# A change to a kernel

A Trainium2 kernel in raw Bass. Each change is traced through the code before it is run; then its result is given, and at the end why.

## The inputs

From the reference program:

~~~python
D_MODEL = 1024
BATCH = 1
SEQ = 256
DEPTH = 1
CHUNK = 64
D_MIX = D_MODEL
D_SSM = D_MIX // 2
SSM_GROUP = 16
N_SSM_GROUPS = D_SSM // SSM_GROUP
SSM_STATE = 64
D_ATT = D_MIX - D_SSM
HEAD_DIM = 64
N_HEADS = D_ATT // HEAD_DIM
Q_BLOCK = 128
N_EXPERTS = 64
TOP_K = 8
N_EXPERT_GROUPS = 8
TOPK_GROUPS = 4
D_EXPERT = 256
D_SHARED = 256
ROUTED_SCALE = 2.5
TOKEN_BLOCK = 128
EPS = 1e-6
DT_MIN = 1e-3
DT_MAX = 1e-1
LAMBDA_RE_MAX = -1e-4
kernel_name = "hymba_s5_stickbreak_moe_block"
_drawn_inputs = setup_inputs
def setup_inputs(seed: int = 0) -> dict:
    key = jax.random.key(seed)
    ks = jax.random.split(key, 32)
    f32 = jnp.float32
    L, G, P, H = DEPTH, N_SSM_GROUPS, SSM_STATE, SSM_GROUP
    nrm = lambda k, shape, s: jax.random.normal(k, shape, f32) * s
    gain = lambda k, shape: 1.0 + 0.01 * jax.random.normal(k, shape, f32)
    d_in = D_SSM + 3 * D_ATT
    return {
        "x": jax.random.normal(ks[0], (BATCH, SEQ, D_MODEL), f32),
        "g_mix": gain(ks[1], (L, D_MODEL)),
        "w_in": nrm(ks[2], (L, D_MODEL, d_in), D_MODEL ** -0.5),
        "lam_re": -0.5 + 0.01 * jax.random.normal(ks[3], (L, G, P), f32),
        "lam_im": jnp.pi * jnp.arange(P, dtype=f32)[None, None, :]
                  + 0.01 * jax.random.normal(ks[4], (L, G, P), f32),
        "b_re": nrm(ks[5], (L, G, P, H), (2.0 * H) ** -0.5),
        "b_im": nrm(ks[6], (L, G, P, H), (2.0 * H) ** -0.5),
        "c_re": nrm(ks[7], (L, G, H, P), (2.0 * P) ** -0.5),
        "c_im": nrm(ks[8], (L, G, H, P), (2.0 * P) ** -0.5),
        "d_skip": jax.random.normal(ks[9], (L, D_SSM), f32),
        "log_step": jax.random.uniform(ks[10], (L, G), f32, math.log(DT_MIN), math.log(DT_MAX)),
        "w_glu": nrm(ks[11], (L, D_SSM, D_SSM), D_SSM ** -0.5),
        "b_glu": nrm(ks[12], (L, D_SSM), 0.01),
        "g_q": gain(ks[13], (L, HEAD_DIM)),
        "g_k": gain(ks[14], (L, HEAD_DIM)),
        "g_out_ssm": gain(ks[15], (L, D_SSM)),
        "g_out_att": gain(ks[16], (L, D_ATT)),
        "w_out": nrm(ks[17], (L, D_MIX, D_MODEL), D_MIX ** -0.5),
        "g_ffn": gain(ks[18], (L, D_MODEL)),
        "w_router": nrm(ks[19], (L, D_MODEL, N_EXPERTS), D_MODEL ** -0.5),
        "router_bias": nrm(ks[20], (L, N_EXPERTS), 0.01),
        "e_w1": nrm(ks[21], (L, N_EXPERTS, D_MODEL, D_EXPERT), D_MODEL ** -0.5),
        "e_w3": nrm(ks[22], (L, N_EXPERTS, D_MODEL, D_EXPERT), D_MODEL ** -0.5),
        "e_w2": nrm(ks[23], (L, N_EXPERTS, D_EXPERT, D_MODEL), D_EXPERT ** -0.5),
        "s_w1": nrm(ks[24], (L, D_MODEL, D_SHARED), D_MODEL ** -0.5),
        "s_w3": nrm(ks[25], (L, D_MODEL, D_SHARED), D_MODEL ** -0.5),
        "s_w2": nrm(ks[26], (L, D_SHARED, D_MODEL), D_SHARED ** -0.5),
    }
def setup_inputs(seed=0):
    import zlib
    import numpy as np
    out = dict(_drawn_inputs(seed))
    spreads = {}
    factors = {}
    for name, (base, spread) in spreads.items():
        noise = np.random.default_rng([zlib.crc32(name.encode()), seed]).standard_normal(out[name].shape)
        drawn = base * np.exp(spread * noise) if base else spread * noise
        out[name] = __import__('jax').numpy.asarray(drawn.astype(out[name].dtype))
    for name, factor in factors.items():
        out[name] = (out[name] * factor).astype(out[name].dtype)
    return out
~~~

## The kernel

This version passes the check below. Parts that the changes do not touch are left out, as marked.

~~~python
from contextlib import ExitStack
import numpy as np
import concourse.bass as bass
from concourse import mybir
FP32 = mybir.dt.float32
BF16 = mybir.dt.bfloat16
I32 = mybir.dt.int32
ALU = mybir.AluOpType
ACT = mybir.ActivationFunctionType
AX = mybir.AxisListType
D = 1024
T = 256
DS = 512
KT = D // 128
# ... lines 15 to 19 left out
E, TOPK, NG, GE, TOPG = 64, 8, 8, 8, 4
F = 256
SLOTS = 32
EB = 4
# ... lines 24 to 30 left out
assert MAX_EXTRA % EB == 0 and MAX_EXTRA >= 2 * (T // 2 * TOPK // (SLOTS + 1)) + N_SMALL
# ... lines 32 to 35 left out
COLS = N_FIXED + RANKED
# ... lines 37 to 60 left out
ROUTED_SCALE = 2.5
# ... lines 62 to 75 left out
def build(nc, I, out):
    ctx = ExitStack()
    with ctx:
# ... lines 79 to 91 left out
        ident = sb("ident", 128)
        small = sb("small", 480)
        ps = [ctx.enter_context(nc.psum_tensor(f"bank{i}", [128, 512], FP32)) for i in range(8)]
# ... lines 95 to 163 left out
        Pm = rx(EB * SLOTS).bitcast(BF16).rearrange("p (a e s) -> p a e s", a=2, e=EB)
        PG = rx(2 * EB * SLOTS).rearrange("p (a e s) -> p a e s", a=2, e=EB)
# ... lines 166 to 189 left out
        def rooms_of(before, loads, table, home, end=None):
            if end is not None:
                again = set(sum(table is AT13 and END13[:end] or table is AT2 and END2[:end] or (), ()))
                return [loads + (times(table, s) + LOADS_BEHIND - N_FIRST + 1) if s in home else times(table, s) + (s in again)
                        for s in (END13 if table is AT13 else END2)[end]], (END13 if table is AT13 else END2)[end]
            it = 0 if before is None else before + 1
# ... lines 196 to 203 left out
        scores, biased, mask, gate_r = (two(rt(2 * E)) for _ in range(4))
        sel_repl = rt(2 * 2 * E)
        sel, repl = two(sel_repl[:, 0:2 * E]), two(sel_repl[:, 2 * E:4 * E])
        P0 = sel_repl.rearrange("p (a e s) -> p a e s", a=2, e=EB)
# ... lines 208 to 213 left out
        mask_b = rt(E).bitcast(BF16).rearrange("p (a e) -> p a e", a=2)
        tri_b = rt(64).bitcast(BF16)
        ones_b = rt(64).bitcast(BF16)
# ... lines 217 to 232 left out
        iota = sm(SLOTS)
        gate = rx(2 * COLS).rearrange("p (a e) -> p a e", a=2)
        pos = rx(2 * COLS).rearrange("p (a e) -> p a e", a=2)
        n_before, n_loads = sm(1).bitcast(I32), sm(1).bitcast(I32)
        gsum = sm(2)
        pgT = rx(5 * 128)[0:E].rearrange("p (w t) -> p w t", w=5)
# ... lines 239 to 248 left out
        tot = sorting[:, 384:384 + E]
# ... lines 250 to 253 left out
        names = """x_in nat_in params_in d_in bc_in wq_lo wq_hi wk_in wv_in wo_in glu_in last13_in last13_third_in sh_in pair_in fifth_in part_in up_part wr_in bias_in
        rsx_ready
        consts_ready masks_ready parts_copied angles_ready s5_ready zeroth ones_ready ssx_ready xC_ready xT_ready lb_ready PW_ready turns_ready
# ... lines 257 to 261 left out
        opa_done oa_added ops_done h_ready h_part ssh_ready rsh_ready hs_ready hT_done hT_act hT_dve rest_ready parts_ready lg_done scores_ready mask_ready pos_done slots_ready pgT_done pgT_evac selx_ready
        extra_done route_ready P_ready PG_ready slots_copied rx_ready cnt_done first_done dve_chain pool_chain sh_up sh_silu sh_act sh_T sh_actT acc_added
# ... lines 264 to 266 left out
        S = {n: sem(n) for n in names}
# ... lines 268 to 283 left out
        def _(sp):
            sp.dma_start(first_in[:, :], I["first"]).then_inc(S["params_in"], 16)
            wi = I["w_in"].rearrange("n p (k c) -> n p k c", k=KT)
            for n in range(KT // 2):
                ks = slice(2 * n, 2 * n + 2)
                if n == 2:
                    sp.dma_start(bc_in, I["bc"]).then_inc(S["bc_in"], 16)
                sp.dma_start(w_in[:, 0, ks], wi[0, :, ks]).then_inc(wu_in[n], 16)
# ... lines 292 to 309 left out
            sp.dma_start(sh_room, I["s_w13"][0]).then_inc(S["sh_in"], 16)
            sp.dma_start(room13[4][:, 2048:4096], w13v[EB + 1, :, 2048:4096]).then_inc(S["pair_in"], 16)
            sp.dma_start(sh2, I["s_w2"].rearrange("o (p j) n -> (o p) j n", j=2)).then_inc(S["sh_in"], 16)
# ... lines 313 to 316 left out
            def load_batch(experts_of, before):
                for p in range(NPAIR):
                    sp.wait_ge(S["up_done"], before * NPAIR + (p + 1))
                    for e in (2 * p, 2 * p + 1):
                        load13(HOME13[e], experts_of[e])
                sp.wait_ge(S["down_done"], before * 2 + 2)
# ... lines 323 to 375 left out
            sp.dma_start(bias_bc, I["router_bias"].to_broadcast([128, E])).then_inc(S["bias_in"], 16)
# ... lines 377 to 408 left out
            sp.dma_start(sh_room, I["s_w13"][1]).then_inc(S["sh_in"], 16)
# ... lines 410 to 536 left out
            with sp.Fori(N_FIRST, x_before + 1) as before:
                load_batch(listed(before * EB + (EB + PLAIN_AT - FIRST_PLAIN * EB)), before)
# ... lines 539 to 547 left out
        def _(pool):
# ... lines 549 to 553 left out
            step(nc.gpsimd.memset(ident[:, :], 0.0))
            nc.gpsimd.affine_select(out=ident[:, :], in_=ident[:, :], compare_op=ALU.not_equal, fill=1.0,
                                    base=0, pattern=[[-1, 128]], channel_multiplier=1).then_inc(S["consts_ready"], 1)
            step(nc.gpsimd.memset(negtri[:, :], -1.0))
            nc.gpsimd.affine_select(out=negtri[:, :], in_=negtri[:, :], compare_op=ALU.is_ge, fill=0.0,
                                    base=0, pattern=[[-1, 128]], channel_multiplier=1).then_inc(S["consts_ready"], 1)
            nc.gpsimd.iota(iota, pattern=[[1, SLOTS]], base=1, channel_multiplier=0,
                           allow_small_or_imprecise_dtypes=True).then_inc(S["consts_ready"], 1)
# ... lines 562 to 572 left out
            for have in (1, 2, 4):
                by = [PW[i][:, have:have + 1, :].to_broadcast([128, have, PR]) for i in range(2)]
# ... lines 575 to 580 left out
            step(nc.gpsimd.tensor_copy(decay, rho.unsqueeze(2).to_broadcast([128, PR, C])))
            nc.gpsimd.memset(decay[:, :, 0:1], 0.0).then_inc(S["turns_ready"], 1)
            pool.wait_ge(S["d_in"], 16)
            step(nc.gpsimd.tensor_tensor(Kdiag, ident[0:H, 0:H].unsqueeze(1).to_broadcast([H, G, H]),
                                         dT[0:H, :].unsqueeze(2).to_broadcast([H, G, H]), ALU.mult))
# ... lines 586 to 599 left out
            step(nc.gpsimd.memset(tri_b, 1.0))
            nc.gpsimd.affine_select(out=tri_b, in_=tri_b, compare_op=ALU.is_gt, fill=0.0, base=0,
                                    pattern=[[1, 128]], channel_multiplier=-1).then_inc(S["masks_ready"], 1)
            nc.gpsimd.memset(ones_b, 1.0).then_inc(S["masks_ready"], 1)
# ... lines 604 to 606 left out
            def count_up(t, pattern, base):
                return nc.gpsimd.iota(t, pattern=pattern, base=base, channel_multiplier=0,
# ... lines 609 to 615 left out
            count_up(wide_offs, [[0, N_WIDE], [-SLOTS, 2]], 0)
            step(nc.gpsimd.memset(unranked[0:E, :], 0.0))
            nc.gpsimd.memset(unranked[0:N_FIXED, :], -1000.0)
            nc.gpsimd.iota(e_col, pattern=[[0, 1]], base=0, channel_multiplier=1,
                           allow_small_or_imprecise_dtypes=True).then_inc(S["rx_ready"], 1)
            pool.wait_ge(S["h_ready"], 2)
            nc.gpsimd.tensor_copy(ident_b, ident[:, :]).then_inc(S["masks_ready"], 1)
        @block.tensor
        def _(pe):
            def mm(out_, lhsT, rhs, start=True, stop=True, **kw):
                return nc.tensor.matmul(out_, lhsT, rhs, start=start, stop=stop, **kw)
# ... lines 627 to 637 left out
            def project_qk(n, a, ks=range(KT)):
                for k in ks:
# ... lines 640 to 646 left out
            def project_v(a, ks=range(KT)):
                for k in ks:
# ... lines 649 to 654 left out
            pe.wait_ge(S["consts_ready"], 1)
# ... lines 656 to 658 left out
            for n in range(8):
                if n >= 4:
                    pe.wait_ge(S["E_act"], n - 3)
                for m in range(4):
                    r, i = (4 * n + m) // 2, m % 2
                    last = nc.tensor.transpose(ps[(0, 1, 6, 7)[n % 4]][:, 128 * m:128 * m + 128],
                                               Et[i][:, 128 * r:128 * r + 128], ident[:, :])
# ... lines 666 to 678 left out
            for i in range(2):
                for r in range(4):
                    last = nc.tensor.transpose(ps[i][:, 128 * r:128 * r + 128], Vs[:, 256 * r + 128 * i:256 * r + 128 * i + 128], ident[:, :])
# ... lines 682 to 699 left out
            for i, n in enumerate((0, 2, 1, 3)):
                for m in range(2):
                    for a in range(2):
                        c0 = 512 * (n // 2) + 128 * (2 * (n % 2) + m)
                        last = nc.tensor.transpose(ps[2 + i][:, 256 * m + 128 * a:256 * m + 128 * a + 128],
                                                   qk[:, a, c0:c0 + 128], ident[:, :])
# ... lines 706 to 739 left out
            def s5_output_pair(n):
# ... lines 741 to 744 left out
                for w, st in enumerate((Sr, Si)):
# ... lines 746 to 762 left out
            pe.wait_ge(S["consts_ready"], 2)
# ... lines 764 to 794 left out
            def turn_y():
                pe.wait_ge(S["y5_gelu"], 2)
                for a in range(2):
                    for q in range(4):
                        j = 2 * q + a
                        last = nc.tensor.transpose(ps[a][:, 128 * q:128 * q + 128], ygel[:, 128 * j:128 * j + 128], ident[:, :])
# ... lines 801 to 815 left out
                    pe.wait_ge(S["sso_evac"], 1)
                for k in range(4):
                    last = mm(ps[n][:, :], mixT[:, k, 128 * a:128 * a + 128],
                              w_out[:, k, 512 * hf:512 * hf + 512], k == 0, k == 3)
                last.then_inc(S["ops_done"], 1)
                if a == 0 and hf == 0:
                    sums_of_squares(sqs, 0, 2)
            def turn_h(a):
                pe.wait_ge(S["h_ready"], a + 1)
                av = acc[:, D * a:D * a + D].rearrange("p (m k) -> p k m", k=KT)
# ... lines 826 to 837 stand in the diff
                if k == KT - 1:
                    last.then_inc(S["sh_up"], 1)
            def turn_even(a):
                pe.wait_ge(S["sh_act"], a + 1)
                nc.tensor.transpose(ps[2 + a][:, 0:128], act_s[a], ident[:, :]).then_inc(S["sh_T"], 1)
            project_state(0, 0)
            project_state(0, 1)
# ... lines 845 to 877 stand in the diff
                pe.wait_ge(S["selx_ready"], 1)
                pe.wait_ge(S["pgT_evac"], 1)
                pe.wait_ge(S["rx_ready"], 1)
                for a in range(2):
                    mm(ps[4][:, RANKED * a:RANKED * a + RANKED], pgT[:, a, :], selx[0:E, :], True, False)
                    mm(ps[4][:, RANKED * a:RANKED * a + RANKED], ones_b[0:E, :], offs[0:E, :], False, True)
                    mm(ps[5][:, RANKED * a:RANKED * a + RANKED], pgT[:, 2 + a, :], selx[0:E, :])
                mm(ps[4][:, 2 * RANKED:2 * RANKED + N_SMALL], pgT[:, 4, :], selx[0:E, SMALL_AT:RANKED])
                mm(ps[5][0:1, 2 * RANKED:3 * RANKED], e_col[0:E, :], selx[0:E, :]).then_inc(S["extra_done"], 1)
            def gather_first(n):
                for k in (2 * n, 2 * n + 1):
                    o = ps[6 + n % 2][:, 256 * (k % 2):256 * (k % 2) + 256].rearrange("p (e a s) -> p a e s", e=EB, a=2)
                    for a in range(2):
                        last = mm(o[:, a], hs[:, a, k, :], P0[:, a])
                last.then_inc(S["gath_done"], 1)
            def gather_slices(n, small=False, sh=None):
                for k in (2 * n, 2 * n + 1):
                    o = ps[6 + n % 2][:, 256 * (k % 2):256 * (k % 2) + 256].rearrange("p (e a s) -> p a e s", e=EB, a=2)
                    if sh is not None:
# ... lines 897 to 903 left out
                                last = mm(ps[6 + n % 2][:, 256 * (k % 2):256 * (k % 2) + 128], parts[w][:, a, k, :], Pm[:, a],
                                          a == 0 and w == 0, a == 1 and w == 2)
                            else:
                                last = mm(o[:, a], parts[w][:, a, k, :], Pm[:, a], w == 0, w == 2)
                last.then_inc(S["gath_done"], 1)
            pe.wait_ge(S["P_ready"], 1)
            pe.wait_ge(S["hs_ready"], 2)
            gather_first(0)
            gather_first(1)
            pe.wait_ge(S["xa"], 1)
# ... lines 914 to 919 stand in the diff
                else:
                    pe.wait_ge(S["sh_actT"], 3)
                for k in ks:
                    last = mm(ps[1][:, 0:F], xTg[:, k, 128:256], sh13[:, k, :], k == 0, k == KT - 1)
                if k == KT - 1:
                    last.then_inc(S["sh_up"], 1)
            def shared_turn(a):
                pe.wait_ge(S["sh_act"], a + 3)
                nc.tensor.transpose(ps[1][:, 0:128], act_o[1][:, 0:128], ident[:, :]).then_inc(S["sh_T"], 1)
            def up(it, p, before, kind, loads=None):
                li, slots = rooms_of(before, loads, AT13, HOME13)
                w13, arrived, count = zip(*(weights13(li[2 * p + i], slots[2 * p + i]) for i in range(2)))
                for i in range(2):
                    pe.wait_ge(arrived[i], count[i])
                if isinstance(before, int) and before == 0 and p == 0:
                    pe.wait_ge(S["pair_in"], 32)
                if isinstance(before, int) and before == 0 and p == 1:
                    pe.wait_ge(S["fifth_in"], 32)
                    pe.wait_ge(S["part_in"], 16)
# ... lines 939 to 944 stand in the diff
                        e = 2 * p + i
                        if kind == "small":
                            rows, bank = slice(32 * e, 32 * e + 32), ps[0]
                        else:
                            rows, bank = slice(64 * i, 64 * i + 64), ps[p]
                        last = mm(bank[rows, :], xTg[:, k, 32 * e:32 * e + 32] if kind == "small" else xTg[:, k, 64 * e:64 * e + 64],
                                  w13[i][:, k, :], k == 0, k == KT - 1)
                    if before is None and p == 0 and k == KT // 2 - 1:
                        last.then_inc(S["up_part"], 1)
                last.then_inc(S["up_done"], 1)
            def up_all(it, before, loads=None, end=None):
                li, slots = rooms_of(before, loads, AT13, HOME13, end)
# ... lines 957 to 972 left out
            def turn(it, p, by=1):
                pe.wait_ge(S["act_ready"], it * NPAIR + (p + 1))
                av = act_o[p].rearrange("p (m j) -> p j m", j=2)
                for j in range(2):
                    last = nc.tensor.transpose(ps[p][:, 128 * j:128 * j + 128], av[:, j, :], ident[:, :])
                last.then_inc(S["t_done"], by)
            def down(it, a, before, kind, loads=None, end=None):
                li, slots = rooms_of(before, loads, AT2, HOME2, end)
# ... lines 981 to 985 left out
                for hf in range(2):
                    for j in range(2):
                        for e in range(EB):
                            if kind == "small":
                                t = actT[0][:, j, 32 * e:32 * e + 32]
                            else:
                                c0 = 64 * (e % 2) + SLOTS * a
                                t = actT[e // 2][:, j, c0:c0 + SLOTS]
# ... lines 994 to 996 left out
            def turn_slots(it, kind):
                pe.wait_ge(S["PG_ready"], it + 1)
                for a in range(2):
                    nc.tensor.transpose(ps[6 + a][:, 0:128], PG[:, a], ident[:, :]).then_inc(S["gt_done"], 1)
# ... lines 1001 to 1012 left out
            def down_and_combine_last(it, before, loads):
# ... lines 1014 to 1036 left out
            def batch(before, kind="plain", was="plain", then="plain", shared=False, loads=None, end=None, sh=None, next_sh=None):
                it = 0 if before is None else before + 1
# ... lines 1039 to 1041 left out
                if kind == "small":
                    combine(before, was, shared)
                    turn_slots(it, kind)
                    up_all(it, before, loads, end)
                else:
                    up(it, 0, before, kind, loads)
                    combine(before, was, shared)
                    turn_slots(it, kind)
                    up(it, 1, before, kind, loads)
                if kind != "small":
                    turn(it, 0)
                if sh is not None:
# ... lines 1054 to 1057 left out
                if then is not None:
                    pe.wait_ge(S["P_ready"], it + 2)
# ... lines 1060 to 1063 left out
                elif sh is None:
                    turn(it, 0, 2)
                if then is not None:
                    pe.wait_ge(S["xa"], it * 2 + 3)
                    gather_slices(2, small, next_sh)
                    pe.wait_ge(S["xd"], it * 2 + 3)
                    gather_slices(3, small, next_sh)
                if sh is not None:
                    shared_turn(sh)
                if then is None:
                    pe.wait_ge(S["acc_added"], before * 4 + 4)
                    down_and_combine_last(it, before, loads)
                    return
                for a in range(1 if kind == "small" else 2):
# ... lines 1078 to 1084 stand in the diff
                list_items()
                turn_slots(0, "plain")
                up(0, 1, None, "plain")
                turn(0, 0)
                pe.wait_ge(S["gm_act"], 1)
                pe.wait_ge(S["gm_dve"], 1)
                pe.wait_ge(S["P_ready"], 2)
                pe.wait_ge(S["parts_ready"], 1)
                gather_slices(0)
                gather_slices(1)
                turn(0, 1)
                pe.wait_ge(S["route_ready"], 1)
                pe.wait_ge(S["sh_actT"], 2)
                down(0, 0, None, "plain")
                pe.wait_ge(S["xa"], 3)
                gather_slices(2)
# ... lines 1101 to 1107 stand in the diff
                      FIRST_BATCHES[it + 1] if it + 1 < N_FIRST else "plain", sh=beside(it), next_sh=beside(it + 1))
            x_before = pe.value_load(n_before[0:1, :], min_val=N_NORMAL - 2, max_val=N_NORMAL - 2 + MAX_FULL)
            x_loads = pe.value_load(n_loads[0:1, :], min_val=N_NORMAL - 2 - LOADS_BEHIND,
                                    max_val=N_NORMAL - 2 - LOADS_BEHIND + MAX_FULL)
            with pe.Fori(N_FIRST - 1, x_before) as before:
                batch(before, loads=before - LOADS_BEHIND)
            batch(x_before, then="small", loads=x_loads)
            batch(x_before + 1, "small", then="small", shared=True, loads=x_loads + 1, end=0)
            batch(x_before + 2, "small", "small", None, loads=x_loads + 1, end=1)
        @block.scalar
        def _(act):
            def copy(out_, in_, scale=1.0):
                return nc.scalar.activation(out_, in_, ACT.Copy, scale=scale)
# ... lines 1121 to 1124 left out
            def scale_x(n):
                act.wait_ge(xT_in[n], 16)
                for k in (2 * n, 2 * n + 1):
                    copy(hnC[:, k, :], xT[:, k, :], scale=g_mix[:, k:k + 1]).then_inc(S["xC_ready"], 1)
# ... lines 1129 to 1139 left out
            for k in range(KT):
                copy(chunked(hnT[:, k, :]), hnC[:, k, :].rearrange("p (a q c) -> p a q c", a=2, q=4)).then_inc(S["xT_ready"], 1)
            act.wait_ge(S["s5_ready"], 1)
            act.wait_ge(S["ones_ready"], 1)
            copy(EtV[0][:, :, L - 1, :], Bbar[0])
            copy(EtV[1][:, :, L - 1, :], Bbar[1]).then_inc(S["zeroth"], 1)
            copy(GmV[0][:, :, 0, :], Ct[0])
            copy(GmV[1][:, :, 0, :], Ct[1], scale=-1.0).then_inc(S["zeroth"], 1)
            copy(Tm, ones_col.to_broadcast([128, G * 128]), scale=0.0).then_inc(S["zeroth"], 1)
            for i, (arrived, rows, square) in enumerate((("x_in", acc, reg_b), ("nat_in", x_nat, x_nat))):
# ... lines 1150 to 1167 left out
            for j in range(4):
                last = copy(rsx4[:, j:j + 1], tok_t[:, j:j + 1], scale=tok_y[:, j:j + 1])
            last.then_inc(S["rsx_ready"], 1)
            act.wait_ge(S["rsx_ready"], 1)
            def evac_u(a):
                act.wait_ge(S["u_done"], a + 1)
                copy(uvv[:, a], ps[a][:, :].rearrange("p (g h) -> p g h", g=G), scale=rsx[:, a:a + 1]).then_inc(S["u_evac"], 1)
            evac_u(0)
            evac_u(1)
            def evac_qk(n):
                for a in range(2):
# ... lines 1179 to 1181 left out
                    copy(qk[:, a, 512 * n:512 * n + 512], bank[:, :], scale=rs_nat[:, a:a + 1]).then_inc(S["qk_evac"], 1)
            def evac_v(a):
                act.wait_ge(S["v_done"], a + 1)
                copy(v[:, a, :], ps[6 + a][:, :], scale=rs_nat[:, a:a + 1]).then_inc(S["v_evac"], 1)
            evac_qk(0)
            for n in range(8):
                act.wait_ge(S["E_done"], n + 1)
                copy(Em[:, 512 * n:512 * n + 512], ps[(0, 1, 6, 7)[n % 4]][:, :]).then_inc(S["E_act"], 1)
            act.wait_ge(S["U_ready"], 1)
            for b in range(2):
                act.wait_ge(S["V_done"], b + 1)
                copy(Vs[:, 512 * b:512 * b + 512], ps[b][:, :]).then_inc(S["V_act"], 1)
            evac_qk(1)
            for half in range(2):
                act.wait_ge(S["K_done"], half + 1)
                for m in range(4):
                    copy(Kv[:, 2 * m + half:G:8, :],
                         ps[2 + 2 * half][32 * m:32 * m + H, :].rearrange("p (n x) -> p n x", n=4)).then_inc(S["K_evac"], 1)
            act.wait_ge(S["gq_ready"], 1)
            for i, n in enumerate((0, 2, 1, 3)):
# ... lines 1202 to 1204 left out
                copy(t[:, m:m + 2, :], ps[2 + i][:, :].rearrange("p (m t) -> p m t", m=2), scale=g).then_inc(S["qkT_act"], 1)
# ... lines 1206 to 1216 left out
            def evac_pv(m):
# ... lines 1218 to 1220 left out
                copy(mixT[:, 4 + m, :].rearrange("p (a q c) -> p a q c", a=2, q=4), src, scale=g_oa[:, m:m + 1]).then_inc(S["pv_act"], 1)
# ... lines 1222 to 1241 left out
            copy(mixV[:, 0], ps[0][:, :].rearrange("p (q m c) -> p q m c", q=4, m=4)).then_inc(S["yT_act"], 1)
# ... lines 1243 to 1246 left out
            def scale_h(a):
                act.wait_ge(S["rsh_ready"], a + 1)
                copy(hs[:, a], acc[:, D * a:D * a + D].rearrange("p (m k) -> p k m", k=KT), scale=rsh[:, a:a + 1]).then_inc(S["hs_ready"], 1)
            for a in range(2):
# ... lines 1251 to 1254 left out
                for k in range(4, KT):
                    last = copy(hT[:, k, 128 * a:128 * a + 128], ps[3 + 2 * a][:, 128 * (k - 4):128 * (k - 4) + 128],
                                scale=g_ffn[:, k:k + 1])
                last.then_inc(S["hT_act"], 1)
# ... lines 1259 to 1261 left out
            act.wait_ge(S["lg_done"], 2)
            for a in range(2):
                last = nc.scalar.activation(scores[:, a], ps[7][:, E * a:E * a + E], ACT.Sigmoid, scale=rsh[:, a:a + 1])
            last.then_inc(S["scores_ready"], 1)
            scale_h(1)
            act.wait_ge(S["hs_ready"], 2)
            copy(parts[0], hs).then_inc(S["parts_copied"], 1)
            def shared_silu(a):
                act.wait_ge(S["sh_up"], a + 3)
                nc.scalar.activation(silu_o[1][:, 0:128], ps[1][:, 0:128], ACT.Silu).then_inc(S["sh_silu"], 1)
# ... lines 1272 to 1280 stand in the diff
                for k in (4 * n, 4 * n + 1):
                    last = copy(xTg[:, k, 0:w], ps[6][:, 256 * (k % 2):256 * (k % 2) + w], scale=g_ffn[:, k:k + 1])
                last.then_inc(S["xa"], 1)
            def silu(it, p, by=1):
                act.wait_ge(S["up_done"], it * NPAIR + (p + by))
                nc.scalar.activation(silu_o[p], ps[p][:, 0:256], ACT.Silu).then_inc(S["silu_done"], by)
            def turned(it, p, by=1):
                act.wait_ge(S["t_done"], it * NPAIR + (p + 1))
                copy(actT[p], ps[p][:, 0:256].rearrange("p (j s) -> p j s", j=2)).then_inc(S["actT_ready"], by)
            def y_out(it, a, by=1):
                act.wait_ge(S["down_done"], it * 2 + (a + 1))
                copy(y_s[:, a, 0:512], ps[y_bank(a)][:, :]).then_inc(S["y_act"], by)
            for n in range(4):
                act.wait_ge(S["gath_done"], n + 1)
# ... lines 1295 to 1300 stand in the diff
                act.wait_ge(S["gt_done"], it * 2 + 1)
                copy(PT[:, 0, :], ps[6][:, 0:128]).then_inc(S["gm_act"], 1)
            def batch(it, kind="plain", then="plain", sh=None, next_sh=None):
                by = 2 if kind == "small" else 1
                if kind == "small":
                    slots_out(it)
                    silu(it, 0, by)
                else:
                    silu(it, 0)
                    slots_out(it)
                    silu(it, 1)
                if kind != "small" or sh is not None or then is None:
                    turned(it, 0, by)
                if sh is not None:
                    shared_silu(sh)
                if then is not None:
# ... lines 1317 to 1319 left out
                elif sh is None and then is not None:
                    turned(it, 0, by)
                if then is not None:
                    gathered(it + 1, 1, then == "small", next_sh)
                if sh is not None:
                    act.wait_ge(S["sh_T"], sh + 3)
                    copy(actT_s[sh][:, 1, :], ps[1][:, 0:128]).then_inc(S["sh_actT"], 1)
                if then is None:
                    for n, (c0, c1) in enumerate(LAST_COLUMNS):
                        act.wait_ge(S["down_done"], it * 2 + (n + 1))
                        copy(y_s[:, 0, c0:c1], ps[n % 2][:, 0:c1 - c0]).then_inc(S["y_act"], 1)
# ... lines 1331 to 1335 left out
            for a in range(2):
                act.wait_ge(S["sh_T"], a + 1)
                copy(actT_s[a][:, 0, :], ps[2 + a][:, 0:128]).then_inc(S["sh_actT"], 1)
# ... lines 1339 to 1359 left out
        def _(dve):
# ... lines 1361 to 1365 left out
            def tt(out_, a, b, op):
                return nc.vector.tensor_tensor(out_, a, b, op)
            def ts(out_, a, s1, op0, s2=None, op1=ALU.bypass):
                return nc.vector.tensor_scalar(out_, a, s1, s2, op0, op1)
            def stt(out_, a, s1, b, op0, op1):
                return nc.vector.scalar_tensor_tensor(out=out_, in0=a, scalar=s1, in1=b, op0=op0, op1=op1)
            def rsqrt_of_mean(ss, w, count):
                m, y, t = nm[:, 0:w], ny[:, 0:w], nt[:, 0:w]
                step(ts(m, ss, 1.0 / count, ALU.mult, EPS, ALU.add))
                ts(nh[:, 0:w], m, -0.5, ALU.mult)
                step(ts(y.bitcast(I32), m.bitcast(I32), -0.5, ALU.mult, RSQRT_MAGIC, ALU.add))
                for _ in range(3):
                    step(tt(t, y, y, ALU.mult))
                    step(tt(t, t, nh[:, 0:w], ALU.mult))
                    step(stt(y, t, 1.5, y, ALU.add, ALU.mult))
# ... lines 1381 to 1395 left out
            step(ts(lr, lam_re, -1e-4, ALU.min))
            dve.wait_ge(S["exps_ready"], 1)
            step(tt(mag, lr, ls, ALU.mult))
            ts(rho, mag, float(L), ALU.mult).then_inc(S["angles_ready"], 1)
            step(tt(th, li, ls, ALU.mult))
            step(ts(th2[:, PR:2 * PR], th, float(L), ALU.mult))
            step(ts(turns, th2, 1.0 / TWO_PI, ALU.mult, ROUND_MAGIC, ALU.add))
            step(ts(turns, turns, ROUND_MAGIC, ALU.subtract))
            for part in two_pi_parts():
                step(stt(th2, turns, -part, th2, ALU.mult, ALU.add))
            ts(th2, th2, PI_DOWN, ALU.min, -PI_DOWN, ALU.max).then_inc(S["angles_ready"], 1)
            dve.wait_ge(S["exps_ready"], 2)
            step(tt(cos2, cos2, cos2, ALU.mult))
            step(ts(cos2, cos2, -2.0, ALU.mult, 1.0, ALU.add))
# ... lines 1410 to 1412 left out
            ts(t1, lbr, -1.0, ALU.add)
# ... lines 1414 to 1425 left out
            def over_h(w):
                return w.unsqueeze(2).to_broadcast([128, PR, H])
# ... lines 1428 to 1432 left out
            def products(outs, mats, powers, j0, negative, late=None):
                count = L - 1 if outs is EtV else L
                def over(w):
                    return w.unsqueeze(1).to_broadcast([128, count, PR, H])
                m = [over(w) for w in mats]
                w = [x.unsqueeze(3).to_broadcast([128, count, PR, H]) for x in powers]
# ... lines 1439 to 1444 left out
                if outs is GmV:
# ... lines 1446 to 1448 left out
                if late is not None:
                    late()
                step(tt(tmp, m[1], w[0], ALU.mult))
                if negative:
                    return stt(of[1], of[1], -1.0, flat, ALU.mult, ALU.subtract)
# ... lines 1454 to 1464 left out
            for have in (1, 2, 4, 8, 16):
                by = [rot[i][:, have:have + 1, :].to_broadcast([128, have, PR]) for i in range(2)]
# ... lines 1467 to 1469 left out
            ts(gq, gq, float(DH) ** -0.5, ALU.mult).then_inc(S["gq_ready"], 1)
            def norm_heads(n):
# ... lines 1472 to 1478 left out
                for a in range(2):
                    q3 = qk[:, a, 512 * n:512 * n + 512].rearrange("p (h d) -> p h d", d=DH)
                    tt(q3, q3, y[:, 8 * a:8 * a + 8].unsqueeze(2).to_broadcast([128, 8, DH]), ALU.mult).then_inc(S["qk_normed"], 1)
# ... lines 1482 to 1518 left out
            def clamp(h):
# ... lines 1520 to 1522 left out
                ts(attE[h % 2], ps[2 + h % 4][:, 0:384], 80.0, ALU.min).then_inc(S["zc_ready"], 1)
# ... lines 1524 to 1551 left out
            def add_projection(a, hf, bank, col):
                part = acc[:, D * a + 512 * hf:D * a + 512 * hf + 512]
                return stt(part, bank[:, :], rso[:, col + a:col + a + 1], part, ALU.mult, ALU.add)
# ... lines 1555 to 1570 left out
            for m in range(4):
                ts(mixT[:, m, :], mixT[:, m, :], g_os[:, m:m + 1], ALU.mult).then_inc(S["ys_ready"], 1)
# ... lines 1573 to 1583 left out
            def turn_copy(a, k):
                return ts(hT[:, k, 128 * a:128 * a + 128], ps[2 + 2 * a][:, 128 * k:128 * k + 128], g_ffn[:, k:k + 1], ALU.mult)
            def turned_h(a):
# ... lines 1587 to 1589 left out
                last.then_inc(S["hT_dve"], 1)
            def start_root(a):
                dve.wait_ge(S["ssh_ready"], a + 1)
                m = nm[:, 0:1]
                step(ts(m, ssx[:, a:a + 1], 1.0 / D, ALU.mult, EPS, ALU.add))
                ts(root_h, m, -0.5, ALU.mult)
                step(ts(root.bitcast(I32), m.bitcast(I32), -0.5, ALU.mult, RSQRT_MAGIC, ALU.add))
            def half_step():
                step(stt(root_t, root, root, root_h, ALU.mult, ALU.mult))
            def full_step(a=None):
                if a is None:
                    step(stt(root, root_t, 1.5, root, ALU.add, ALU.mult))
                else:
                    stt(rsh[:, a:a + 1], root_t, 1.5, root, ALU.add, ALU.mult).then_inc(S["rsh_ready"], 1)
# ... lines 1604 to 1627 left out
            step(tt(biased, scores, bias_bc.unsqueeze(1).to_broadcast([128, 2, E]), ALU.add))
# ... lines 1629 to 1633 left out
            gi = gs.unsqueeze(3).to_broadcast([128, 2, NG, NG])
            gj = gs.unsqueeze(2).to_broadcast([128, 2, NG, NG])
            tt(gt_c, gj, gi, ALU.is_gt)
            step(tt(eq_c, gj, gi, ALU.is_equal))
            dve.wait_ge(S["masks_ready"], 3)
            step(tt(eq_c, eq_c, lower.unsqueeze(1).to_broadcast([128, 2, NG, NG]), ALU.mult))
            step(tt(gt_c, gt_c, eq_c, ALU.add))
            step(nc.vector.tensor_reduce(rk1, gt_c, AX.X, ALU.add))
            step(ts(lim, rk1, TOPG - 0.5, ALU.subtract, -LIMIT, ALU.mult))
            b4 = biased.rearrange("p a (g x) -> p a g x", g=NG)
            s4 = sel.rearrange("p a (g x) -> p a g x", g=NG)
            step(tt(s4, b4, lim.unsqueeze(3).to_broadcast([128, 2, NG, GE]), ALU.min))
            for a in range(2):
                step(nc.vector.max(top8[:, a, :], sel[:, a, :]))
                step(nc.vector.match_replace(out=repl[:, a, :], in_to_replace=top8[:, a, :], in_values=sel[:, a, :], imm_value=BIG))
            tt(mask_b, repl, sel, ALU.not_equal).then_inc(S["mask_ready"], 1)
# ... lines 1650 to 1661 stand in the diff
                dve.wait_ge(S["slots_copied"], g)
                for a in range(2):
                    last = tt(Pm[:, a], iota.unsqueeze(1).to_broadcast([128, EB, SLOTS]),
                              pos_b[:, a].unsqueeze(2).to_broadcast([128, EB, SLOTS]), ALU.is_equal)
                last.then_inc(S["P_ready"], 1)
            def place_gates(g):
                dve.wait_ge(S["P_ready"], g + 1)
# ... lines 1669 to 1680 stand in the diff
                step(nc.vector.tensor_copy(cnt2[c, :], ps[4][c, 0:2]))
                tt(most[c, :], cnt2[c, 0:1], cnt2[c, 1:2], ALU.max)
                step(tt(cnt[c, :], cnt2[c, 0:1], cnt2[c, 1:2], ALU.add))
                row = ps[4][c, E:2 * E]
                ts(beats, row, cnt[c, :], ALU.is_gt)
                ts(over32[c, :], cnt[c, :], float(SLOTS), ALU.is_gt)
                step(stt(ties, row, cnt[c, :], tri_b[c, 0:E], ALU.is_equal, ALU.mult))
                step(tt(beats, beats, ties, ALU.add))
                step(nc.vector.tensor_reduce(rank[c, :], beats[:, N_FIXED:E], AX.X, ALU.add))
                step(tt(rank[c, :], rank[c, :], unranked[c, :], ALU.add))
                ts(wide[c, :], rank[c, :], N_WIDE - 0.5, ALU.is_lt)
                step(ts(lone[c, :], rank[c, :], N_WIDE + N_PLAIN - 0.5, ALU.is_gt))
                step(stt(wide[c, :], rank[c, :], -0.5, wide[c, :], ALU.is_gt, ALU.mult))
                step(tt(lone[c, :], lone[c, :], over32[c, :], ALU.mult))
                ts(depth0[c, :], wide[c, :], 1.0, ALU.add)
                step(stt(more[c, :], most[c, :], float(SLOTS), wide[c, :], ALU.is_gt, ALU.mult))
                step(tt(depth0[c, :], depth0[c, :], lone[c, :], ALU.subtract))
                step(tt(more[c, :], lone[c, :], more[c, :], ALU.subtract))
                for full in range(SLOTS, T // 2, SLOTS):
                    step(stt(more[c, :], most[c, :], float(full), more[c, :], ALU.is_gt, ALU.add))
                nc.vector.tensor_copy(more_b[c, :], more[c, :]).then_inc(S["cnt_done"], 1)
                ts(selx[c, :], iota_rank[c, :], rank[c, :], ALU.is_equal)
                step(ts(lone[c, :], lone[c, :], -1.0, ALU.mult, 1.0, ALU.add))
            def choose_items():
                dve.wait_ge(S["first_done"], 1)
                nc.vector.tensor_copy(first[c, :], ps[5][c, 508:509])
                step(ts(n_full, ps[5][:, 509:510], 1.0 / EB, ALU.mult, 0.5 - 0.5 / EB, ALU.add))
                step(ts(n_full, n_full, ROUND_MAGIC, ALU.add))
                step(ts(n_full, n_full, ROUND_MAGIC, ALU.subtract))
                ts(n_before, n_full, float(N_NORMAL - 2), ALU.add)
                ts(n_loads, n_full, float(N_NORMAL - 2 - LOADS_BEHIND), ALU.add)
                ts(selx[c, SMALL_AT:RANKED], selx[c, SMALL_AT:RANKED], lone[c, :], ALU.mult)
                step(ts(depth[c, :], iota_x[c, :], first[c, :], ALU.subtract))
                extra = selx[c, EXTRA_AT:SMALL_AT]
                step(ts(extra, depth[c, :], more[c, :], ALU.is_lt))
                step(stt(extra, depth[c, :], 0.0, extra, ALU.is_ge, ALU.mult))
                nc.vector.memset(offs[c, :], 0.0)
                step(ts(depth[c, :], depth[c, :], depth0[c, :], ALU.add, -float(SLOTS), ALU.mult))
                tt(offs[c, 0:PLAIN_AT], wide_offs[c, :], selx[c, 0:PLAIN_AT], ALU.mult)
                tt(offs[c, EXTRA_AT:SMALL_AT], depth[c, :], extra, ALU.mult).then_inc(S["selx_ready"], 1)
            def take_list():
                dve.wait_ge(S["extra_done"], 1)
                n = RANKED
                step(nc.vector.tensor_copy(pos[:, :, N_FIXED:COLS], ps[4][:, 0:2 * n].rearrange("p (a k) -> p a k", a=2)))
                nc.vector.tensor_copy(pos[:, 1, N_FIXED + SMALL_AT:COLS], ps[4][:, 2 * n:2 * n + N_SMALL])
                nc.vector.tensor_copy(gate[:, :, N_FIXED:COLS], ps[5][:, 0:2 * n].rearrange("p (a k) -> p a k", a=2))
                nc.vector.tensor_copy(experts[0:1, :], ps[5][0:1, 2 * n:3 * n]).then_inc(S["route_ready"], 1)
            def gathered(g, n, small=False, sh=None):
                dve.wait_ge(S["gath_done"], g * 4 + (2 * n + 2))
                w = 128 if small and sh is None else 256
                for k in (4 * n + 2, 4 * n + 3):
                    last = ts(xTg[:, k, 0:w], ps[7][:, 256 * (k % 2):256 * (k % 2) + w], g_ffn[:, k:k + 1], ALU.mult)
                last.then_inc(S["xd"], 1)
            def shared_activate(a):
# ... lines 1735 to 1740 stand in the diff
            for a in range(2):
                dve.wait_ge(S["sh_silu"], a + 1)
                stt(act_s[a], ps[2 + a][:, 128:256], rsh[:, a:a + 1], silu_s[a], ALU.mult, ALU.mult).then_inc(S["sh_act"], 1)
            rank_experts()
            dve.wait_ge(S["parts_copied"], 1)
            dve.wait_ge(S["gath_done"], 4)
            tt(rest, hs, parts[0], ALU.subtract).then_inc(S["rest_ready"], 1)
            choose_items()
            dve.wait_ge(S["parts_copied"], 2)
            dve.wait_ge(S["rest_ready"], 1)
# ... lines 1751 to 1760 left out
            def add_batch(it, added, order=(0, 1, 2, 3)):
                if added is not None:
                    dve.wait_ge(S["acc_added"], added)
                for n, c in enumerate(order):
# ... lines 1765 to 1767 left out
            def batch(before, kind="plain", then="plain", at=None, sh=None, next_sh=None):
                it = 0 if before is None else before + 1
# ... lines 1770 to 1772 left out
                if isinstance(before, int) and before == 0:
                    add_batch(before, None)
                else:
                    add_batch(before, before * 4)
                slots_out(it)
                if then is not None:
# ... lines 1779 to 1784 left out
                if sh is not None:
                    shared_activate(sh)
                if then is not None:
                    gathered(it + 1, 0, then == "small", next_sh)
                    gathered(it + 1, 1, then == "small", next_sh)
                if then is None:
# ... lines 1791 to 1812 left out
            with dve.Fori(N_FIRST - 1, x_before) as before:
                batch(before, at=before * EB + (2 * EB + N_FIXED + PLAIN_AT - FIRST_PLAIN * EB))
# ... lines 1815 to 1820 left out
            for n, (c0, c1) in enumerate(LAST_COLUMNS):
# ... lines 1822 to 1864 left out
~~~

## The check

Each version is built for the chip and then run in the instruction-level simulator with its race detector on. The run must end, and the outputs must be finite and agree with the reference within bounds. A version can fail by a data race, a semaphore race, a deadlock, NaN or inf, wrong values, a read of memory that it has not written, or a refusal by the build. The simulator fills memory that was never written with NaN and refuses most reads of bytes that still belong to an earlier tile.

## Change 1, to the kernel above

~~~diff
--- before.py
+++ after.py
@@ -826,12 +826,13 @@
                 for k in range(KT):
                     last = nc.tensor.transpose(ps[2 + 2 * a + k // 4][:, 128 * (k % 4):128 * (k % 4) + 128], av[:, k, :], ident[:, :])
                 last.then_inc(S["hT_done"], 1)
-            def router_logits(a):
+            def router_logits(a, ks):
                 pe.wait_ge(S["hT_act"], a + 1)
                 pe.wait_ge(S["hT_dve"], a + 1)
-                for k in range(KT):
+                for k in ks:
                     last = mm(ps[7][:, E * a:E * a + E], hT[:, k, 128 * a:128 * a + 128], w_rt[:, k, :], k == 0, k == KT - 1)
-                last.then_inc(S["lg_done"], 1)
+                if k == KT - 1:
+                    last.then_inc(S["lg_done"], 1)
             def shared_even(a, ks):
                 for k in ks:
                     last = mm(ps[2 + a][:, 0:F], hT[:, k, 128 * a:128 * a + 128], sh13[:, k, :], k == 0, k == KT - 1)
@@ -845,33 +846,35 @@
             project_state(1, 0)
             turn_h(0)
             project_state(1, 1)
-            pe.wait_ge(S["sh_in"], 32)
-            pe.wait_ge(S["hT_act"], 1)
-            pe.wait_ge(S["hT_dve"], 1)
-            shared_even(0, range(0, 2))
-            turn_h(1)
             pe.wait_ge(S["wr_in"], 16)
             pe.wait_ge(S["h_part"], 1)
-            router_logits(0)
-            router_logits(1)
-            shared_even(0, range(2, KT))
-            shared_even(1, range(KT))
+            router_logits(0, range(0, 4))
+            turn_h(1)
+            router_logits(0, range(4, KT))
+            pe.wait_ge(S["sh_in"], 32)
+            shared_even(0, range(0, 1))
+            router_logits(1, range(KT))
+            shared_even(0, range(1, KT))
+            shared_even(1, range(0, 6))
             pe.wait_ge(S["mask_ready"], 1)
             pe.wait_ge(S["masks_ready"], 1)
             pe.wait_ge(S["masks_ready"], 2)
             mm(ps[6][:, 0:2 * E], tri_b, mask_b)
             mm(ps[4][0:E, 0:1], mask_b[:, 0, :], ones_b[:, 0:1])
             mm(ps[4][0:E, 1:2], mask_b[:, 1, :], ones_b[:, 0:1])
-            mm(ps[6][:, 192:192 + E], tri_b, mask_b[:, 1, :], True, False)
-            mm(ps[6][:, 192:192 + E], ones_b, mask_b[:, 0, :], False, True)
+            mm(ps[5][:, 0:E], tri_b, mask_b[:, 1, :], True, False)
+            mm(ps[5][:, 0:E], ones_b, mask_b[:, 0, :], False, True)
             mm(ps[4][0:E, E:2 * E], ones_b[:, 0:E], mask_b[:, 0, :], True, False)
             mm(ps[4][0:E, E:2 * E], ones_b[:, 0:E], mask_b[:, 1, :], False, True).then_inc(S["pos_done"], 1)
+            shared_even(1, range(6, KT))
+            def turn_table(w, t):
+                return nc.tensor.transpose(ps[1][0:E, 128 * w:128 * w + 128], t, ident[:, :])
             pe.wait_ge(S["slots_ready"], 1)
-            for w, t in enumerate((pos[:, 0, 0:E], pos[:, 1, 0:E], gate[:, 0, 0:E], gate[:, 1, 0:E])):
-                last = nc.tensor.transpose(ps[1][0:E, 128 * w:128 * w + 128], t, ident[:, :])
-            nc.tensor.transpose(ps[0][0:E, 0:128], tot, ident[:, :]).then_inc(S["pgT_done"], 1)
+            turn_table(0, pos[:, 0, 0:E])
+            turn_table(1, pos[:, 1, 0:E])
             def count_extras():
                 pe.wait_ge(S["cnt_done"], 1)
+                pe.wait_ge(S["pgT_evac"], 1)
                 mm(ps[5][0:E, 508:509], tri_b[0:E, 0:E], more_b[0:E, :])
                 mm(ps[5][:, 509:510], ones_b[0:E, :], more_b[0:E, :]).then_inc(S["first_done"], 1)
             def list_items():
@@ -914,6 +917,10 @@
             gather_first(2)
             pe.wait_ge(S["xd"], 1)
             gather_first(3)
+            pe.wait_ge(S["slots_ready"], 2)
+            turn_table(2, gate[:, 0, 0:E])
+            turn_table(3, gate[:, 1, 0:E])
+            nc.tensor.transpose(ps[5][0:E, 128:256], tot, ident[:, :]).then_inc(S["pgT_done"], 1)
             def shared_up(a, ks):
                 if a == 0:
                     pe.wait_ge(S["sh_in"], 48)
@@ -939,6 +946,8 @@
                 if isinstance(before, int) and before == SHARED_BESIDE[1] and p == 1:
                     pe.wait_ge(S["sh_actT"], 4)
                 for k in range(KT):
+                    if before is None and p == 0 and k == KT // 2:
+                        count_extras()
                     if before is None and p == 0 and k % 2 == 0:
                         pe.wait_ge(S["xd" if k % 4 else "xa"], k // 4 + 1)
                     for i in range(2):
@@ -1078,7 +1087,6 @@
                     pe.wait_ge(S["acc_added"], before * 4 + (2 * a + 2))
                     down(it, a, before, kind, loads, end)
             def first_batch():
-                pe.wait_ge(S["pgT_evac"], 1)
                 up(0, 0, None, "plain")
                 turn_even(0)
                 turn_even(1)
@@ -1101,7 +1109,6 @@
                 pe.wait_ge(S["xd"], 3)
                 gather_slices(3)
                 down(0, 1, None, "plain")
-            count_extras()
             first_batch()
             for it in range(1, N_FIRST):
                 batch(it - 1, FIRST_BATCHES[it], FIRST_BATCHES[it - 1],
@@ -1272,9 +1279,6 @@
             act.wait_ge(S["sh_up"], 2)
             for a in range(2):
                 nc.scalar.activation(silu_s[a], ps[2 + a][:, 0:128], ACT.Silu, scale=rsh[:, a:a + 1]).then_inc(S["sh_silu"], 1)
-            act.wait_ge(S["pgT_done"], 1)
-            copy(pgT[:, 0:4, :], ps[1][0:E, :].rearrange("p (w t) -> p w t", w=4))
-            copy(pgT[:, 4, :], ps[0][0:E, 0:128]).then_inc(S["pgT_evac"], 1)
             def gathered(g, n, small=False, sh=None):
                 act.wait_ge(S["gath_done"], g * 4 + (2 * n + 1))
                 w = 128 if small and sh is None else 256
@@ -1295,6 +1299,9 @@
                 for k in (2 * n, 2 * n + 1):
                     last = copy(xTg[:, k, :], ps[6 + n % 2][:, 256 * (k % 2):256 * (k % 2) + 256], scale=g_ffn[:, k:k + 1])
                 last.then_inc(S["xd" if n % 2 else "xa"], 1)
+            act.wait_ge(S["pgT_done"], 1)
+            copy(pgT[:, 0:4, :], ps[1][0:E, :].rearrange("p (w t) -> p w t", w=4))
+            copy(pgT[:, 4, :], ps[5][0:E, 128:256]).then_inc(S["pgT_evac"], 1)
             act.wait_ge(S["rest_ready"], 1)
             copy(parts[1], rest).then_inc(S["parts_copied"], 1)
             def slots_out(it):
@@ -1650,12 +1657,19 @@
             step(tt(mask, repl, sel, ALU.not_equal))
             step(tt(gate_r, scores, mask, ALU.mult))
             step(nc.vector.tensor_reduce(gsum, gate_r, AX.X, ALU.add))
+            dve.wait_ge(S["pos_done"], 1)
+            stt(pos[:, :, 0:E], ps[6][:, 0:2 * E].rearrange("p (a e) -> p a e", a=2), 1.0, mask, ALU.add, ALU.mult).then_inc(S["slots_ready"], 1)
+            dve.wait_ge(S["consts_ready"], 3)
+            dve.wait_ge(S["slots_ready"], 1)
+            for a in range(2):
+                last = tt(P0[:, a], iota.unsqueeze(1).to_broadcast([128, EB, SLOTS]),
+                          pos[:, a, 0:EB].unsqueeze(2).to_broadcast([128, EB, SLOTS]), ALU.is_equal)
+            last.then_inc(S["P_ready"], 1)
+            stt(tot, ps[5][:, 0:E], 1.0, mask[:, 1], ALU.add, ALU.mult)
             step(nc.vector.reciprocal(gsum, gsum))
             for a in range(2):
-                ts(gate[:, a, 0:E], gate_r[:, a, :], gsum[:, a:a + 1], ALU.mult, ROUTED_SCALE, ALU.mult)
-            dve.wait_ge(S["pos_done"], 1)
-            stt(pos[:, :, 0:E], ps[6][:, 0:2 * E].rearrange("p (a e) -> p a e", a=2), 1.0, mask, ALU.add, ALU.mult)
-            stt(tot, ps[6][:, 192:192 + E], 1.0, mask[:, 1], ALU.add, ALU.mult).then_inc(S["slots_ready"], 1)
+                last = ts(gate[:, a, 0:E], gate_r[:, a, :], gsum[:, a:a + 1], ALU.mult, ROUTED_SCALE, ALU.mult)
+            last.then_inc(S["slots_ready"], 1)
             def place(g, at):
                 nc.vector.tensor_copy(gate_b, gate[:, :, bass.ds(at, EB)])
                 nc.vector.tensor_copy(pos_b, pos[:, :, bass.ds(at, EB)]).then_inc(S["slots_copied"], 1)
@@ -1669,12 +1683,6 @@
                 for a in range(2):
                     last = tt(PG[:, a], Pm[:, a], gate_b[:, a].unsqueeze(2).to_broadcast([128, EB, SLOTS]), ALU.mult)
                 last.then_inc(S["PG_ready"], 1)
-            dve.wait_ge(S["consts_ready"], 3)
-            dve.wait_ge(S["slots_ready"], 1)
-            for a in range(2):
-                last = tt(P0[:, a], iota.unsqueeze(1).to_broadcast([128, EB, SLOTS]),
-                          pos[:, a, 0:EB].unsqueeze(2).to_broadcast([128, EB, SLOTS]), ALU.is_equal)
-            last.then_inc(S["P_ready"], 1)
             c = slice(0, E)
             def rank_experts():
                 dve.wait_ge(S["rx_ready"], 1)
@@ -1735,6 +1743,7 @@
                 dve.wait_ge(S["sh_silu"], a + 3)
                 tt(act_o[1][:, 0:128], silu_o[1][:, 0:128], ps[1][:, 128:256], ALU.mult).then_inc(S["sh_act"], 1)
             dve.wait_ge(S["P_ready"], 1)
+            dve.wait_ge(S["slots_ready"], 2)
             for a in range(2):
                 last = tt(PG[:, a], P0[:, a], gate[:, a, 0:EB].unsqueeze(2).to_broadcast([128, EB, SLOTS]), ALU.mult)
             last.then_inc(S["PG_ready"], 1)
~~~

### Trace

1. The hunks in order.
   - PE `router_logits(a, ks)`: split over k, with `lg_done` only at k == 7.
   - PE main order: half of logits 0, then `turn_h(1)`, the rest of logits 0, shared k=0, logits 1, shared 0 k=1..7, shared 1 k=0..5. `wr_in` and `h_part` are now waited on before `turn_h(1)`. The late-half ranks move from ps[6] 192:256 to ps[5] 0:64. Shared 1 k=6..7 follows `pos_done`. Two pos transposes remain on ps[1], and `count_extras` gains a `pgT_evac` wait.
   - PE after `gather_first(3)`: wait `slots_ready` 2, two gate transposes, and `tot` into ps[5] 128:256.
   - PE `up`: `count_extras()` at k == 4 of the first pair. The `pgT_evac` wait leaves `first_batch`, and the standalone call goes.
   - ACT: the pgT copies move behind the four xTg evacuations, and the `tot` copy reads ps[5].
   - DVE: pos first (`slots_ready` 1), P0 (`P_ready` 1), `tot`, reciprocal, gate (`slots_ready` 2). The PG build waits for `slots_ready` 2.

2. Logits split. `router_logits(0, range(0, 4))` starts at k=0 in ps[7] 0:64. `turn_h(1)` writes ps[4] and ps[5] only, then k=4..7 continue with start false. Does any start strike bank 7 between? None does. `router_logits(1)` starts in ps[7] 64:128 only after group 0 is complete; its start clears bits and leaves data, as the Trainium skill's PSUM page states. `lg_done` goes to 1, then 2, and ACT waits for 2.

3. What guarded ps[7] before? The old first logits stood after `turn_h(1)`, hence after `h_ready` 2. Now `h_part` 1, `hT_act` 1, `hT_dve` 1 and `wr_in` 16 precede them. If ps[7] still held a projection for a=1, this would be a race. The banks of the projections and the increment of `h_part` are left out. The printed `h_part` wait still precedes the first logits write. It was needed after `h_ready` 2 or was redundant; either way no printed line shows a reader of ps[7] outstanding. This remains a residual risk, as does a hypothetical `h_part` increment that needs `hT_done` 2.

4. Shared group 0. The k=0 matmul starts in ps[2] 0:256. Transposed h 0 lived in ps[2] and ps[3]; `hT_dve` 1 and `hT_act` 1 were waited on in `router_logits(0, ...)`. Logits 1 touches bank 7 only. k=1..7 accumulate and give `sh_up` 1. Group 1 in ps[3] starts at k=0, pauses after k=5 while banks 6, 4 and 5 are written, and resumes at 6 and 7, giving `sh_up` 2. The call for k=0 has no increment. `sh_in` 32 still precedes the first use of sh13.

5. Is ps[5] free for the rank matmuls? It held half of transposed h 1, read by ACT for `hT_act` 2. `router_logits(1, ...)` waits for `hT_act` 2 and `hT_dve` 2 first, so ps[5] and ps[4] are free. The pair is start true, then false, both on columns 0:64. `pos_done` rides on a later matmul; matmuls complete in program order, so ps[5] is covered.

6. DVE sequence. mask, gate_r and gsum are each made in a `step`. Then `pos_done` 1, the pos write, and `slots_ready` 1 awaited before P0 reads pos. P0 overlays `sel_repl`, whose last readers are mask_b and the stepped mask, both earlier. `tot` reads ps[5] and mask: one PSUM tensor and one SBUF tensor, which is legal. `step(reciprocal)` precedes the gate writes reading gsum. PG reads P0 after `P_ready` 1 and gate after `slots_ready` 2. The definition of `sorting`, which holds `tot`, is left out; gate_r is a separate `rt` allocation, and nothing printed makes them overlap.

7. Does PE overrun a DVE read? `gather_first(0)` writes ps[6] after `P_ready` 1, and the pos read of ps[6] finished before P0 began. The old second reader of ps[6], `tot`, would now come after `P_ready`, but it reads ps[5], so the bank move covers exactly that hazard. ps[7] is released as before through `hs_ready` 2, issued by ACT after its sigmoid reads. The next PE write to ps[5] is the `tot` transpose, behind `slots_ready` 2; that increment is on the last gate op, following `tot` on strict-FIFO DVE and past a stepped reciprocal. This also makes `tot` available to the transpose.

8. ps[1]: columns 0:256 receive pos transposes after `slots_ready` 1, and 256:512 the gates after `slots_ready` 2. Gathers between use banks 6 and 7. ACT reads all four blocks after `pgT_done` 1, which is on the last transpose. The next writer of ps[1] is `up(0, 1, None, "plain")`. `first_batch` lost its wait; however, `up(0, 0, ...)` runs `count_extras` at k == 4, which waits for `pgT_evac` 1. ps[0] is now written by k=0..3 before that wait, but `tot` no longer sits in ps[0], so no pending ACT reader is there.

9. `count_extras` writes ps[5] 508 and 509. ACT's ps[5] copy carries `pgT_evac`, which was waited on, and DVE's `tot` read is older. more_b comes through `cnt_done` 1. The ps[0] accumulation is in another bank, so no bits are lost. `up_part` fires at k=3, before the insertion. `before is None` holds only for the first batch, so it runs once. `list_items` writes ps[5] after `selx_ready`, behind DVE's copies of 508 and 509; its own `pgT_evac` wait is satisfied.

10. Could the waits form a cycle? By hand:
    - PE reaches `sh_up` 2 right after `pos_done`. DVE gives `slots_ready` 1, `P_ready` 1 and `slots_ready` 2 without further PE work.
    - ACT passes `sh_up` 2, does both silus, then the loop: `gath_done` 1 gives xa 1, 2 gives xd 1, 3 gives xa 2, 4 gives xd 2. `gather_first(2)` and `(3)` need xa 1 and xd 1.
    - PE then gives `pgT_done`, and ACT gives `pgT_evac`.
    - DVE does PG, act_s on `sh_silu` 1 and 2, `rank_experts` giving `cnt_done`, then `rest` on `gath_done` 4. Only then does `choose_items` wait for `first_done`.
    - PE in `up` passes k=0..3 on xa 1 and xd 1, then meets `cnt_done` and `pgT_evac`, both reachable, and gives `first_done`. k=4 and k=6 need xa 2 and xd 2, which exist.
    - ACT's next wait, `rest_ready`, comes before `choose_items` on DVE.
    No cycle appears. First-batch weights now gate `first_done`; a load depending on it could only be in omitted lines, and the list is produced later anyway.

11. Does `rank_experts` disturb `tot` while PE transposes it? Its start waits for `sh_silu` 2, which did not order it behind `pgT_done` in the earlier version either. Its printed outputs are cnt2, beats, ranks and similar; their offsets are omitted, and their order against PE is as loose as before. ps[4] counts are read under the already observed `pos_done`, and PE does not write ps[4] until `list_items`.

12. Weighing. Bank moves and waits fit together: `tot` leaves ps[6] so `P_ready` can be early, and leaves ps[0] so `up(0, 0)` can start. The riskiest new access is `up(0, 1)` writing ps[1] over the transposed tables, closed by `pe.wait_ge(S["pgT_evac"], 1)` inside `count_extras` at k == 4. The remaining doubt is the early ps[7] write behind the unseen `h_part`; a race there would be the likeliest failure. The forecast is a pass.

Verdict before the run: it passes the check (chance of passing: 86 in 100).

### Result

The version passed the check. It also gave the right result on a Trainium2 chip.

## Why change 1 passed

A near version failed with a data race:

~~~text
PsumBankConflict: PSUM bank conflict (core 0): PE WRITE(bank6) and the earlier DVE READ(bank6) both use PSUM bank 6, partitions 0-31, and nothing orders them: the earlier instruction is DVE instruction #267 and engine PE is only synchronized with DVE instructions through #266.
Prior Instruction I-5751 : DVE TensorScalarPtr out=[dt.float32@wreg_set+8576:[[16384, 128], [1, 64]]] in=[dt.float32@bank6_set+192:[[512, 128], [1, 64]], 1, dt.float32@wreg_set+9024:[[16384, 128], [1, 64]]] op0=AluOpType.add reverse0=False op1=AluOpType.mult reverse1=False apply_transpose=False is_tensor_scalar_addr=False is_scalar_tensor_tensor=True is_tensor_tensor_scan=False negate_second_output=False 
[cut]
~~~

From that version to this one:

~~~diff
--- before.py
+++ after.py
@@ -863,6 +863,6 @@
             mm(ps[4][0:E, 0:1], mask_b[:, 0, :], ones_b[:, 0:1])
             mm(ps[4][0:E, 1:2], mask_b[:, 1, :], ones_b[:, 0:1])
-            mm(ps[6][:, 192:192 + E], tri_b, mask_b[:, 1, :], True, False)
-            mm(ps[6][:, 192:192 + E], ones_b, mask_b[:, 0, :], False, True)
+            mm(ps[5][:, 0:E], tri_b, mask_b[:, 1, :], True, False)
+            mm(ps[5][:, 0:E], ones_b, mask_b[:, 0, :], False, True)
             mm(ps[4][0:E, E:2 * E], ones_b[:, 0:E], mask_b[:, 0, :], True, False)
             mm(ps[4][0:E, E:2 * E], ones_b[:, 0:E], mask_b[:, 1, :], False, True).then_inc(S["pos_done"], 1)
@@ -875,4 +875,5 @@
             def count_extras():
                 pe.wait_ge(S["cnt_done"], 1)
+                pe.wait_ge(S["pgT_evac"], 1)
                 mm(ps[5][0:E, 508:509], tri_b[0:E, 0:E], more_b[0:E, :])
                 mm(ps[5][:, 509:510], ones_b[0:E, :], more_b[0:E, :]).then_inc(S["first_done"], 1)
@@ -920,5 +921,5 @@
             turn_table(2, gate[:, 0, 0:E])
             turn_table(3, gate[:, 1, 0:E])
-            nc.tensor.transpose(ps[4][0:E, 128:256], tot, ident[:, :]).then_inc(S["pgT_done"], 1)
+            nc.tensor.transpose(ps[5][0:E, 128:256], tot, ident[:, :]).then_inc(S["pgT_done"], 1)
             def shared_up(a, ks):
                 if a == 0:
@@ -1301,5 +1302,5 @@
             act.wait_ge(S["pgT_done"], 1)
             copy(pgT[:, 0:4, :], ps[1][0:E, :].rearrange("p (w t) -> p w t", w=4))
-            copy(pgT[:, 4, :], ps[4][0:E, 128:256]).then_inc(S["pgT_evac"], 1)
+            copy(pgT[:, 4, :], ps[5][0:E, 128:256]).then_inc(S["pgT_evac"], 1)
             act.wait_ge(S["rest_ready"], 1)
             copy(parts[1], rest).then_inc(S["parts_copied"], 1)
@@ -1665,5 +1666,5 @@
                           pos[:, a, 0:EB].unsqueeze(2).to_broadcast([128, EB, SLOTS]), ALU.is_equal)
             last.then_inc(S["P_ready"], 1)
-            stt(tot, ps[6][:, 192:192 + E], 1.0, mask[:, 1], ALU.add, ALU.mult)
+            stt(tot, ps[5][:, 0:E], 1.0, mask[:, 1], ALU.add, ALU.mult)
             step(nc.vector.reciprocal(gsum, gsum))
             for a in range(2):
~~~

The easiest place to break was the early `P_ready`. DVE now raises it on the last P0 write, before `stt(tot, ps[5][:, 0:E], ...)`. PE waits for `P_ready` 1 and `hs_ready` 2, and `gather_first(0)` then writes ps[6]. That wait covers DVE only through the P0 write. It covers the `pos` read of ps[6], which is complete at `slots_ready` 1, but not the `tot` read.

In the near version `tot` read `ps[6][:, 192:192 + E]`. The message shows that read as DVE #267 at bank6+192, with PE synchronized only through #266. #266 is likely the P0 write carrying `P_ready`, and the PE write is likely `gather_first(0)`, since the message names only its bank. Disjoint columns do not help: the PSUM page puts the collision at bank and quadrant.

Moving both rank matmuls and the read to ps[5] removes the pair. The next PE write to ps[5] is the `tot` transpose, behind `slots_ready` 2, which DVE raises after `tot` and a stepped reciprocal. The later writes at 508 and 509 wait for `pgT_evac`.

In the kernel before the change the same ps[6] read was safe, because `tot` carried `slots_ready` and DVE waited on it before building P0, so `P_ready` came after the read.

The trace in hindsight. The forecast was right. Step 7 decided it: it names the old `tot` read of ps[6], places it after `P_ready`, and closes it by the move to ps[5]. Step 12 ranks `up(0, 1)` on ps[1] as riskiest, yet `list_items` also waits for `pgT_evac` before it; the wait in `count_extras` matters more for ps[5], as step 9 shows. Steps 3, 6, 10 and 11 rested partly on left-out lines: the `h_part` increment, the layout of `sorting`, the loads and the offsets of the ranking buffers. The passing run settles these doubts for the checker; the separate chip run gave the right result, but by itself proves no ordering.

To carry over. When a semaphore increment is moved ahead of a later PSUM read on the same engine, list every read that the increment used to cover, and check by bank and quadrant, not by column, whether the waiting engine's next writes touch a bank still being read.
